# A change to a kernel

A Trainium2 kernel in Tile. Each change is traced through the code before it is run; then its result is given, and at the end why.

## The inputs

From the reference program:

~~~python
D_MODEL = 2048
BATCH = 1
SEQ = 256
DEPTH = 1
MEM_LEN = 256
ATT_HEADS = 8
HEAD_DIM = 128
ATT_WIDTH = ATT_HEADS * HEAD_DIM
IDX_HEADS = 16
IDX_DIM = 64
TOPK_MAX = 256
Q_BLOCK = 128
POOL_WINDOWS = (2, 4, 8, 16)
N_POOL = len(POOL_WINDOWS)
POOL_GROUP = 128
POOL_WIDTH = N_POOL * POOL_GROUP
MEM_HEADS = 4
MEM_WIDTH = MEM_HEADS * HEAD_DIM
N_BRANCH = 3
D_FF = 5632
ALPHA = (2 * DEPTH) ** 0.25
BETA = (8 * DEPTH) ** -0.25
LN_EPS = 1e-5
SPLIT_SIZES = (ATT_WIDTH, ATT_WIDTH, ATT_WIDTH, IDX_HEADS * IDX_DIM, IDX_DIM, IDX_HEADS, POOL_WIDTH, MEM_WIDTH, N_BRANCH * D_MODEL)
SPLIT_IDX = tuple(int(v) for v in np.cumsum(SPLIT_SIZES)[:-1])
D_IN = int(sum(SPLIT_SIZES))
kernel_name = "hybrid_dsa_pool_mem_macaron_deepnorm"
f32 = jnp.float32
_drawn_inputs = setup_inputs
def setup_inputs(seed: int = 0) -> dict:
    key = jax.random.key(seed)
    ks = jax.random.split(key, 21)
    L, D = DEPTH, D_MODEL
    def n(k, shape, scale):
        return jax.random.normal(k, shape, jnp.float32) * scale
    return {
        "x": n(ks[0], (BATCH, SEQ, D), 1.0),
        "mem": n(ks[1], (BATCH, MEM_LEN, D), 1.0),
        "w_ffn1_up": n(ks[2], (L, D, 2 * D_FF), D ** -0.5),
        "w_ffn1_down": n(ks[3], (L, D_FF, D), BETA * D_FF ** -0.5),
        "ln1_g": 1.0 + n(ks[4], (L, D), 0.02),
        "ln1_b": n(ks[5], (L, D), 0.02),
        "w_in": n(ks[6], (L, D, D_IN), D ** -0.5),
        "b_gate": n(ks[7], (L, N_BRANCH * D), 0.1),
        "w_mem_kv": n(ks[8], (L, D, 2 * MEM_WIDTH), D ** -0.5),
        "w_pool": n(ks[9], (L, N_POOL, POOL_GROUP, POOL_GROUP), POOL_GROUP ** -0.5),
        "pool_scale": 1.0 + n(ks[10], (L, POOL_WIDTH), 0.02),
        "w_br_att": n(ks[11], (L, ATT_WIDTH, D), ATT_WIDTH ** -0.5),
        "w_br_pool": n(ks[12], (L, POOL_WIDTH, D), POOL_WIDTH ** -0.5),
        "w_br_mem": n(ks[13], (L, MEM_WIDTH, D), MEM_WIDTH ** -0.5),
        "w_out": n(ks[14], (L, D, D), BETA * D ** -0.5),
        "ln2_g": 1.0 + n(ks[15], (L, D), 0.02),
        "ln2_b": n(ks[16], (L, D), 0.02),
        "w_ffn2_up": n(ks[17], (L, D, 2 * D_FF), D ** -0.5),
        "w_ffn2_down": n(ks[18], (L, D_FF, D), BETA * D_FF ** -0.5),
        "ln3_g": 1.0 + n(ks[19], (L, D), 0.02),
        "ln3_b": n(ks[20], (L, D), 0.02),
    }
def setup_inputs(seed=0):
    import zlib
    import numpy as np
    out = dict(_drawn_inputs(seed))
    spreads = {}
    factors = {'b_gate': 5.65,
     'pool_scale': 166.624,
     'ln2_g': 2.717,
     'ln2_b': 2.872,
     'ln3_g': 24.785,
     'ln3_b': 24.433,
     'mem': 4.005,
     'ln1_b': 3.775,
     'w_mem_kv': 3.942,
     'w_br_mem': 3.864,
     'w_br_att': 6.968}
    for name, (base, spread) in spreads.items():
        noise = np.random.default_rng([zlib.crc32(name.encode()), seed]).standard_normal(out[name].shape)
        drawn = base * np.exp(spread * noise) if base else spread * noise
        out[name] = __import__('jax').numpy.asarray(drawn.astype(out[name].dtype))
    for name, factor in factors.items():
        out[name] = (out[name] * factor).astype(out[name].dtype)
    return out
~~~

## The kernel

This version passes the check below.

~~~python
from contextlib import ExitStack
import numpy as np
import concourse.bass as bass
import concourse.tile as tile
from concourse import mybir
from concourse._compat import with_exitstack
F32 = mybir.dt.float32
F32R = mybir.dt.float32r
AF = mybir.ActivationFunctionType
ALU = mybir.AluOpType
AX = mybir.AxisListType
PSUM = bass.MemoryType.PSUM
DRAM = bass.MemoryType.DRAM
P = 128
SEQ = 256
D_MODEL = 2048
D_FF = 5632
KD = D_MODEL // P
KF = D_FF // P
NFF = D_FF // 512
ND = D_MODEL // 512
ATT_HEADS = 8
IDX_HEADS = 16
MEM_HEADS = 4
TOPK = 64
WINDOWS = (2, 4, 8, 16)
ALPHA = 2.0 ** 0.25
EPS = 1e-5
SCALE = P ** -0.5
BIG = 1e38
TAKEN = -3e38
W_CHUNKS = dict(q=(0, 1), k=(2, 3), v=(4, 5), qi=(6, 7), u=(8,), qm=(9,))
GL0 = 10
class Layer:
    def __init__(self, ctx, tc):
        self.tc, self.nc = tc, tc.nc
        pool = lambda name, **kw: ctx.enter_context(tc.tile_pool(name=name, bufs=1, **kw))
        self.sb = pool("sb")
        self.ps = pool("ps", space=PSUM)
        self.dram = pool("dram", space=DRAM)
        self.n = 0
    def tile(self, tag, shape, dt=F32, bufs=1):
        self.n += 1
        return self.sb.tile(shape, dt, name=f"{tag}_{self.n}", tag=tag, bufs=bufs)
    def page(self, dt=F32, tag="pg"):
        return self.tile(tag, [P, 1024], dt, 27 if tag == "pg" else 6)
    def pages(self, n, dt=F32R, tags=()):
        return [self.page(dt, tags[i] if i < len(tags) else "pg") for i in range(n)]
    def tmp(self, shape=(P, 512), dt=F32):
        return self.tile("tmp", list(shape), dt, 4)
    def acc(self):
        self.n += 1
        return self.ps.tile([P, 512], F32, name=f"acc_{self.n}", tag="acc", bufs=4)
    def tr(self):
        self.n += 1
        return self.ps.tile([P, 512], F32, name=f"tr_{self.n}", tag="tr", bufs=4)
    def split(self, h, l, src):
        self.nc.scalar.copy(h, src)
        self.nc.vector.tensor_sub(l, src, h.bitcast(F32))
    def split_scaled(self, h, l, src, scale):
        self.nc.scalar.activation(h, src, AF.Copy, scale=scale)
        self.nc.vector.scalar_tensor_tensor(l, src, scale, h.bitcast(F32), op0=ALU.mult, op1=ALU.subtract)
    def raw(self, shape=(P, 4, 512)):
        return self.tile("raw", list(shape), F32, 3)
    def load_w(self, src):
        raw = self.raw()
        self.nc.sync.dma_start(raw, src)
        out = []
        for i in range(2):
            h = self.tile("wh", [P, 2, 512], F32R, 4)
            l = self.tile("wl", [P, 2, 512], F32R, 4)
            self.split(h, l, raw[:, 2 * i:2 * i + 2, :])
            out.append((h, l))
        return out
    def gemm(self, act, w, groups, tail=0):
        nc = self.nc
        accs = [self.acc(), self.acc()]
        kts = 4 * groups
        def step(tt, kt, wh, wl):
            ah, al = act(kt, tt)
            for i, (a, b) in enumerate(((ah, wh), (ah, wl), (al, wh))):
                nc.tensor.matmul(accs[tt], lhsT=a, rhs=b, start=kt == 0 and i == 0, stop=kt == kts - 1 and i == 2)
        held = []
        for g in range(groups):
            ws = self.load_w(w[g])
            parts = [(4 * g + kk, ws[kk // 2][0][:, kk % 2, :], ws[kk // 2][1][:, kk % 2, :]) for kk in range(4)]
            if g >= groups - tail:
                held += parts
                continue
            for part in parts:
                for tt in range(2):
                    step(tt, *part)
        for tt in range(2):
            for part in held:
                step(tt, *part)
        return accs
    def act_pages(self, hp, lp):
        def act(kt, tt):
            s = slice((kt % 4) * 256 + tt * P, (kt % 4) * 256 + tt * P + P)
            return hp[kt // 4][:, s], lp[kt // 4][:, s]
        return act
    def transpose4(self, src):
        t = self.tr()
        for i in range(4):
            self.nc.tensor.transpose(t[:, i * P:(i + 1) * P], src[:, i * P:(i + 1) * P], self.ident)
        return t
    @staticmethod
    def part(page, tt):
        return page.rearrange("p (k t) -> p k t", k=4)[:, :, tt * P:(tt + 1) * P]
    def to_feature(self, src, hpage, lpage, tt, scale=None):
        t = self.transpose4(src).rearrange("p (k t) -> p k t", k=4)
        h, l = self.part(hpage, tt), self.part(lpage, tt)
        if scale is None:
            self.split(h, l, t)
        else:
            self.split_scaled(h, l, t, scale)
    def load_split_T(self, src, hp, lp):
        for i in range(2):
            raw = self.raw((P, 2, 1024))
            self.nc.sync.dma_start(raw, src[:, 8 * i:8 * i + 8, :].rearrange("p (a k) t -> p a (k t)", a=2))
            for j in range(2):
                self.split(hp[2 * i + j], lp[2 * i + j], raw[:, j, :])
    def ffn(self, xh, xl, w_up, w_down, resid, g, b, finish, before_last=None):
        nc = self.nc
        act = self.act_pages(xh, xl)
        hh, hl = [], []
        for j in range(NFF):
            a = self.gemm(act, w_up[j], 4)
            u = self.gemm(act, w_up[NFF + j], 4)
            ph, pl = self.page(F32R), self.page(F32R)
            for tt in range(2):
                t = self.tmp()
                nc.scalar.activation(t, a[tt], AF.Tanh, scale=0.5)
                nc.vector.scalar_tensor_tensor(t, t, 1.0, a[tt], op0=ALU.add, op1=ALU.mult)
                nc.vector.scalar_tensor_tensor(t, t, 0.25, u[tt], op0=ALU.mult, op1=ALU.mult)
                self.to_feature(t, ph, pl, tt)
            hh.append(ph)
            hl.append(pl)
        self.project_norm(self.act_pages(hh, hl), w_down, KF // 4, resid, g, b, finish, before_last)
    def project_norm(self, act, w, groups, resid, g, b, finish, before_last=None):
        nc = self.nc
        z = [self.page(tag="gt") for _ in range(ND)]
        gb = [self.page(tag="gt" if i < 2 else "pg") for i in range(ND)]
        stats = [self.tile("stats", [P, ND, 6], F32, 2) for _ in range(2)]
        for n in range(ND):
            s = slice(512 * n, 512 * n + 512)
            for tt in range(2):
                nc.gpsimd.dma_start(z[n][:, 512 * tt:512 * tt + 512], resid[tt * P:(tt + 1) * P, s])
            for i, v in enumerate((g, b)):
                nc.gpsimd.dma_start(gb[n][:, 512 * i:512 * i + 512],
                                    bass.AP(tensor=v.tensor, offset=v.offset + 512 * n, ap=[[0, P], [1, 512]]))
        for n in range(ND):
            if n == ND - 1 and before_last is not None:
                before_last()
            accs = self.gemm(act, w[n], groups, tail=2 if n == ND - 1 else 0)
            for tt in range(2):
                zz = z[n][:, 512 * tt:512 * tt + 512]
                nc.vector.scalar_tensor_tensor(zz, zz, ALPHA, accs[tt], op0=ALU.mult, op1=ALU.add)
                nc.vector.bn_stats(stats[tt][:, n, :], zz)
        sink = finish()
        for tt in range(2):
            with self.tc.high_priority():
                mv = self.tile("mv", [P, 8], F32, 2)
                nc.vector.bn_aggr(mv[:, 0:2], stats[tt])
                nc.vector.tensor_scalar(mv[:, 2:3], mv[:, 1:2], EPS, None, op0=ALU.add)
                nc.gpsimd.tensor_tensor(mv[:, 3:4], mv[:, 2:3], self.mhalf, op=ALU.pow)
                nc.vector.scalar_tensor_tensor(mv[:, 4:5], mv[:, 3:4], mv[:, 3:4], mv[:, 2:3],
                                               op0=ALU.mult, op1=ALU.mult)
                nc.vector.tensor_scalar(mv[:, 5:6], mv[:, 4:5], -0.5, 1.5, op0=ALU.mult, op1=ALU.add)
                nc.vector.tensor_mul(mv[:, 6:7], mv[:, 3:4], mv[:, 5:6])
                for n in range(ND):
                    zz = z[n][:, 512 * tt:512 * tt + 512]
                    nc.vector.scalar_tensor_tensor(zz, zz, mv[:, 0:1], gb[n][:, :512],
                                                   op0=ALU.subtract, op1=ALU.mult)
                    nc.vector.scalar_tensor_tensor(zz, zz, mv[:, 6:7], gb[n][:, 512:],
                                                   op0=ALU.mult, op1=ALU.add)
                    sink(tt, n, zz)
    def norm_to_feature(self, dram):
        def finish():
            hp = self.pages(ND)
            lp = self.pages(ND)
            self.out_pages = (hp, lp)
            def sink(tt, n, zz):
                self.to_feature(zz, hp[n], lp[n], tt)
                self.nc.gpsimd.dma_start(dram[tt * P:(tt + 1) * P, 512 * n:512 * n + 512], zz)
            return sink
        return finish
    def softmax(self, s, src, m):
        nc = self.nc
        st = self.tile("sm", [P, 4], F32, 4)
        nc.vector.tensor_reduce(st[:, 0:1], src, axis=AX.X, op=ALU.max, negate=True)
        nc.scalar.activation(s, src, AF.Exp, bias=st[:, 0:1], accum_out=st[:, 1:2])
        nc.vector.reciprocal(st[:, 2:3], st[:, 1:2])
        nc.vector.tensor_scalar(s, s, st[:, 2:3], None, op0=ALU.mult)
    def mm3(self, out, ah, al, bh, bl, start=True, stop=True):
        for i, (a, b) in enumerate(((ah, bh), (ah, bl), (al, bh))):
            self.nc.tensor.matmul(out, lhsT=a, rhs=b, start=start and i == 0, stop=stop and i == 2)
    def attend_heads(self, heads, qh, ql, kh, kl, vh, vl, oh, ol, base, causal, bias=None):
        nc = self.nc
        for i0 in range(0, heads, 2):
            o = self.tr()
            for i in (i0, i0 + 1):
                pt = self.tr()
                for tt in range(2):
                    m = P if causal and tt == 0 else 2 * P
                    qs = slice(i * 256 + tt * P, i * 256 + tt * P + P)
                    ks = slice(i * 256, i * 256 + m)
                    sc = self.tr()
                    self.mm3(sc[:, :m], qh[:, qs], ql[:, qs], kh[:, ks], kl[:, ks])
                    s = self.tile("s1", [P, 256], F32, 4)
                    if bias is not None:
                        dist, msel = bias
                        nc.vector.scalar_tensor_tensor(s[:, :m], dist[:, tt, :m], 2.0 ** -(base + i + 1), sc[:, :m],
                                                       op0=ALU.mult, op1=ALU.add)
                        nc.vector.tensor_tensor(s[:, :m], s[:, :m], msel[:, tt, :m], op=ALU.min)
                        self.softmax(s[:, :m], s[:, :m], m)
                    else:
                        self.softmax(s[:, :m], sc[:, :m], m)
                    for st in range(m // P):
                        c = (st * 2 + tt) * P
                        nc.tensor.transpose(pt[:, c:c + P], s[:, st * P:(st + 1) * P], self.ident)
                ph = self.tile("pt", [P, 2, 256], F32R, 2)
                pl = self.tile("pt", [P, 2, 256], F32R, 2)
                if causal:
                    for st in range(2):
                        self.split(ph[:, st, st * P:], pl[:, st, st * P:], pt[:, st * 384:st * 256 + 256])
                else:
                    self.split(ph.rearrange("p a t -> p (a t)"), pl.rearrange("p a t -> p (a t)"), pt)
                oo = o[:, (i - i0) * 256:(i - i0) * 256 + 256]
                for st in range(2):
                    t0 = P if causal and st else 0
                    vs = slice(st * 512 + i * P, st * 512 + i * P + P)
                    self.mm3(oo[:, t0:], vh[:, vs], vl[:, vs], ph[:, st, t0:], pl[:, st, t0:],
                             start=st == 0, stop=st == 1)
            c = slice(i0 * 256, i0 * 256 + 512)
            self.split(oh[:, c], ol[:, c], o)
@with_exitstack
def layer_kernel(ctx: ExitStack, tc: tile.TileContext, x, xT, memT, up1, down1, w_in, w_ki, w_wi, b_gate, w_kv, w_pool,
                 pool_scale, br_att, br_pool, br_mem, w_out, up2, down2, ln, consts, band_c, out):
    nc = tc.nc
    L = Layer(ctx, tc)
    L.ident = L.tile("ident", [P, P])
    nc.gpsimd.dma_start(L.ident, consts[:, 2048:2176])
    L.mhalf = L.tile("mhalf", [P, 1])
    nc.gpsimd.memset(L.mhalf, -0.5)
    pscale = L.tile("pscale", [P, 4])
    nc.gpsimd.dma_start(pscale, pool_scale)
    h1_d = L.dram.tile([SEQ, D_MODEL], F32, name="h1_d")
    h2_d = L.dram.tile([SEQ, D_MODEL], F32, name="h2_d")
    xh = L.pages(ND, tags=("gt",) * 3)
    xl = L.pages(ND, tags=("gt",) * 3)
    L.load_split_T(xT, xh, xl)
    mem = {}
    def load_mem():
        mem["h"], mem["l"] = L.pages(ND), L.pages(ND)
        L.load_split_T(memT, mem["h"], mem["l"])
    L.ffn(xh, xl, up1, down1, x, ln[0], ln[1], L.norm_to_feature(h1_d), load_mem)
    hh, hl = L.out_pages
    act = L.act_pages(hh, hl)
    def feature_chunk(accs, scale=None):
        ph, pl = L.page(F32R), L.page(F32R)
        for tt in range(2):
            t = L.tmp()
            if scale is None:
                nc.scalar.copy(t, accs[tt])
            else:
                nc.scalar.activation(t, accs[tt], AF.Copy, scale=scale)
            L.to_feature(t, ph, pl, tt)
        return ph, pl
    def token_chunk(accs):
        ph, pl = L.page(F32R), L.page(F32R)
        for tt in range(2):
            c = slice(512 * tt, 512 * tt + 512)
            L.split(ph[:, c], pl[:, c], accs[tt])
        return ph, pl
    mact = L.act_pages(mem["h"], mem["l"])
    km = feature_chunk(L.gemm(mact, w_kv[0], 4))
    vm = token_chunk(L.gemm(mact, w_kv[1], 4))
    def proj(name, i=0):
        return L.gemm(act, w_in[W_CHUNKS[name][i]], 4)
    dc = L.page()
    nc.gpsimd.dma_start(dc, consts[:, :1024])
    dist = dc[:, :512].rearrange("p (a s) -> p a s", a=2)
    cm = dc[:, 512:].rearrange("p (a s) -> p a s", a=2)
    kwh, kwl = L.pages(2), L.pages(2)
    raw = L.raw((P, 2, 1024))
    nc.sync.dma_start(raw, w_ki)
    for i in range(2):
        L.split(kwh[i], kwl[i], raw[:, i, :])
    rawi = L.tile("s1", [P, 256], F32, 4)
    nc.gpsimd.dma_start(rawi, w_wi)
    wih, wil = L.tile("s1", [P, 256], F32R, 4), L.tile("s1", [P, 256], F32R, 4)
    L.split(wih, wil, rawi)
    ki = L.page(F32R)
    nc.vector.memset(ki.bitcast(F32), 0.0)
    kt_ps = L.tr()
    for kt in range(KD):
        c = slice((kt % 8) * P, (kt % 8) * P + P)
        t = slice((kt % 4) * 256, (kt % 4) * 256 + 256)
        L.mm3(kt_ps[:, :256], kwh[kt // 8][:, c], kwl[kt // 8][:, c], hh[kt // 4][:, t], hl[kt // 4][:, t],
              start=kt == 0, stop=kt == KD - 1)
    for i in range(2):
        r, c = slice(64 * i, 64 * i + 64), slice(256 * i, 256 * i + 256)
        L.split(ki[r, c], ki[r, 512 + 256 * i:768 + 256 * i], kt_ps[r, :256])
    kih, kil = (ki[:, 512 * i:512 * i + 512].rearrange("p (a s) -> p a s", a=2) for i in range(2))
    wts = L.tile("wts", [P, 2, IDX_HEADS])
    for tt in range(2):
        wp = L.tr()
        for kt in range(KD):
            ah, al = act(kt, tt)
            c = slice(kt * IDX_HEADS, (kt + 1) * IDX_HEADS)
            L.mm3(wp[:, :IDX_HEADS], ah, al, wih[:, c], wil[:, c], start=kt == 0, stop=kt == KD - 1)
        nc.vector.tensor_scalar(wts[:, tt, :], wp[:, :IDX_HEADS], IDX_HEADS ** -0.5, None, op0=ALU.mult)
    sel = L.page()
    score = sel[:, :512].rearrange("p (a s) -> p a s", a=2)
    msel = sel[:, 512:].rearrange("p (a s) -> p a s", a=2)
    for ch in range(2):
        qih, qil = feature_chunk(proj("qi", ch))
        for i in range(4):
            for tt in range(2):
                m = P * (tt + 1)
                lg = L.tr()
                qs = slice(i * 256 + tt * P, i * 256 + tt * P + P)
                lgv = lg[:, :2 * m].rearrange("p (a s) -> p a s", a=2)
                L.mm3(lgv, qih[:, qs], qil[:, qs], kih[:, :, :m], kil[:, :, :m])
                rl = L.tmp()
                nc.scalar.activation(rl[:, :2 * m], lg[:, :2 * m], AF.Relu, scale=64 ** -0.5)
                for a in range(2):
                    hd = ch * 8 + i * 2 + a
                    if hd == 0:
                        nc.vector.tensor_scalar(score[:, tt, :m], rl[:, :m], wts[:, tt, 0:1], None, op0=ALU.mult)
                    else:
                        nc.vector.scalar_tensor_tensor(score[:, tt, :m], rl[:, a * m:a * m + m], wts[:, tt, hd:hd + 1],
                                                       score[:, tt, :m], op0=ALU.mult, op1=ALU.add)
    for tt in range(2):
        m = P * (tt + 1)
        work = score[:, tt, :m]
        nc.vector.tensor_tensor(work, work, cm[:, tt, :m], op=ALU.min)
        for r in range(TOPK // 8):
            m8 = L.tile("m8", [P, 8], F32, 2)
            nc.vector.max(m8, work)
            nc.vector.match_replace(work, m8, work, TAKEN)
        nc.vector.tensor_scalar(work, work, -2e38, 2 * BIG, op0=ALU.is_le, op1=ALU.mult)
        nc.vector.scalar_tensor_tensor(msel[:, tt, :m], work, -BIG, cm[:, tt, :m], op0=ALU.add, op1=ALU.min)
    qm = feature_chunk(proj("qm"), SCALE)
    mh, ml = L.page(F32R), L.page(F32R)
    L.attend_heads(MEM_HEADS, *qm, *km, *vm, mh, ml, 0, False)
    u = token_chunk(proj("u"))
    rc = L.page()
    nc.gpsimd.dma_start(rc, consts[:, 1024:2048])
    band = [L.page(F32R), L.page(F32R)]
    raw = L.raw((P, 2, 1024))
    nc.gpsimd.dma_start(raw, band_c)
    for i in range(2):
        nc.vector.tensor_copy(band[i], raw[:, i, :])
    raw = L.tmp()
    nc.gpsimd.dma_start(raw, w_pool)
    wph, wpl = L.tmp(dt=F32R), L.tmp(dt=F32R)
    L.split(wph, wpl, raw)
    ph, pl = L.page(F32R), L.page(F32R)
    for g in range(4):
        ps = L.tr()
        for st in range(2):
            for i in range(2):
                nc.tensor.matmul(ps[:, st * P:256], lhsT=u[i][:, st * 512 + g * P:st * 512 + g * P + P],
                                 rhs=band[st][:, g * 256 + st * P:g * 256 + 256],
                                 start=st == 0 and i == 0, stop=st == 1 and i == 1)
        pooled = L.tile("s1", [P, 256], F32, 4)
        nc.vector.tensor_mul(pooled, ps[:, :256], rc[:, g * 256:g * 256 + 256])
        qh, ql = L.tile("s1", [P, 256], F32R, 4), L.tile("s1", [P, 256], F32R, 4)
        L.split(qh, ql, pooled)
        mx = L.tr()
        L.mm3(mx[:, :256], wph[:, g * P:g * P + P], wpl[:, g * P:g * P + P], qh, ql)
        c = slice(g * 256, g * 256 + 256)
        L.split_scaled(ph[:, c], pl[:, c], mx[:, :256], pscale[:, g:g + 1])
    gates = {}
    def gate(c):
        for br in range(3):
            n = br * ND + c
            accs = L.gemm(act, w_in[GL0 + n], 4)
            bg = L.tmp()
            nc.gpsimd.dma_start(bg, bass.AP(tensor=b_gate.tensor, offset=b_gate.offset + 512 * n, ap=[[0, P], [1, 512]]))
            gt = gates[br, c] = L.page(tag="gt")
            for tt in range(2):
                s = gt[:, 512 * tt:512 * tt + 512]
                nc.vector.tensor_add(s, accs[tt], bg)
                nc.scalar.activation(s, s, AF.Tanh, scale=0.5)
    ah, al = L.pages(2), L.pages(2)
    def attend(hf):
        q = feature_chunk(proj("q", hf), SCALE)
        k = feature_chunk(proj("k", hf))
        v = token_chunk(proj("v", hf))
        L.attend_heads(4, *q, *k, *v, ah[hf], al[hf], 4 * hf, True, (dist, msel))
    attend(0)
    gate(0)
    attend(1)
    gate(1)
    yh, yl = [], []
    def branch(c):
        acts = ((L.act_pages(ah, al), br_att, 2), (L.act_pages([ph], [pl]), br_pool, 1),
                (L.act_pages([mh], [ml]), br_mem, 1))
        for br, (a, w, groups) in enumerate(acts):
            accs = L.gemm(a, w[c], groups)
            gt = gates[br, c]
            for tt in range(2):
                s = gt[:, 512 * tt:512 * tt + 512]
                nc.vector.scalar_tensor_tensor(s, s, 1.0, accs[tt], op0=ALU.add, op1=ALU.mult)
        yh.append(L.page(F32R))
        yl.append(L.page(F32R))
        for tt in range(2):
            g = [gates[br, c][:, 512 * tt:512 * tt + 512] for br in range(3)]
            nc.vector.tensor_add(g[0], g[0], g[1])
            nc.vector.tensor_add(g[0], g[0], g[2])
            L.to_feature(g[0], yh[c], yl[c], tt, 0.5)
    branch(0)
    gate(2)
    branch(1)
    gate(3)
    branch(2)
    branch(3)
    L.project_norm(L.act_pages(yh, yl), w_out, 4, h1_d, ln[2], ln[3], L.norm_to_feature(h2_d))
    def finish():
        def sink(tt, n, zz):
            nc.sync.dma_start(out[tt * P:(tt + 1) * P, 512 * n:512 * n + 512], zz)
        return sink
    L.ffn(*L.out_pages, up2, down2, h2_d, ln[4], ln[5], finish)
def _w(a):
    k, n = a.shape
    return np.ascontiguousarray(a.reshape(k // 512, 4, P, n // 512, 512).transpose(3, 0, 2, 1, 4))
def _t(a):
    return np.ascontiguousarray(a.T.reshape(-1, P, a.shape[0]).transpose(1, 0, 2))
def _constants():
    f = np.float32
    pos = np.arange(SEQ)
    dist = pos[None, :] - pos[:, None]
    tiles = lambda a: a.reshape(2, P, SEQ).transpose(1, 0, 2).reshape(P, 2 * SEQ)
    cnt = np.minimum(pos[None, :] + 1, np.array(WINDOWS)[:, None])
    rc = np.broadcast_to((f(1.0) / cnt.astype(f)).reshape(1, -1), (P, 4 * SEQ))
    consts = np.concatenate([tiles(dist).astype(f), tiles(np.where(dist <= 0, BIG, -BIG)).astype(f), rc,
                             np.eye(P, dtype=f)], axis=1)
    band = np.stack([((dist <= 0) & (dist > -w)).T * 1.0 for w in WINDOWS])
    band -= np.eye(SEQ)[None] * cnt[:, None, :]
    band = band.reshape(4, 2, P, SEQ).transpose(2, 1, 0, 3).reshape(P, 2, 4 * SEQ)
    return np.ascontiguousarray(consts, dtype=f), np.ascontiguousarray(band, dtype=f)
def kernel(x, mem, w_ffn1_up, w_ffn1_down, ln1_g, ln1_b, w_in, b_gate, w_mem_kv, w_pool, pool_scale, w_br_att,
           w_br_pool, w_br_mem, w_out, ln2_g, ln2_b, w_ffn2_up, w_ffn2_down, ln3_g, ln3_b):
    import concourse.bacc as bacc
    from concourse.bass_utils import run_bass_kernel_spmd
    consts, band = _constants()
    wi = np.asarray(w_in)[0]
    ki = wi[:, 4096:4160]
    rows = lambda a: np.ascontiguousarray(a.reshape(KD, P, -1).transpose(1, 0, 2))
    arrays = dict(
        x=np.ascontiguousarray(np.asarray(x)[0]),
        xT=_t(np.asarray(x)[0]),
        memT=_t(np.asarray(mem)[0]),
        up1=_w(np.asarray(w_ffn1_up)[0]),
        down1=_w(np.asarray(w_ffn1_down)[0]),
        w_in=_w(np.concatenate([wi[:, :4096], wi[:, 4176:]], axis=1)),
        w_ki=rows(np.concatenate([ki, ki], axis=1)).reshape(P, 2, 1024),
        w_wi=rows(wi[:, 4160:4176]).reshape(P, 256),
        b_gate=np.ascontiguousarray(np.asarray(b_gate)[0]),
        w_kv=_w(np.asarray(w_mem_kv)[0]),
        w_pool=np.ascontiguousarray(np.asarray(w_pool)[0].transpose(1, 0, 2)).reshape(P, 512),
        pool_scale=np.ascontiguousarray(np.asarray(pool_scale)[0].reshape(4, P).T),
        br_att=_w(np.asarray(w_br_att)[0]),
        br_pool=_w(np.asarray(w_br_pool)[0]),
        br_mem=_w(np.asarray(w_br_mem)[0]),
        w_out=_w(np.asarray(w_out)[0]),
        up2=_w(np.asarray(w_ffn2_up)[0]),
        down2=_w(np.asarray(w_ffn2_down)[0]),
    )
    for n, a in zip(("g1", "b1", "g2", "b2", "g3", "b3"), (ln1_g, ln1_b, ln2_g, ln2_b, ln3_g, ln3_b)):
        arrays[n] = np.ascontiguousarray(np.asarray(a)[0])
    arrays["consts"], arrays["band"] = consts, band
    nc = bacc.Bacc("TRN2", target_bir_lowering=False, num_devices=1)
    aps = {n: nc.dram_tensor(f"in_{n}", a.shape, mybir.dt.from_np(a.dtype), kind="ExternalInput").ap()
           for n, a in arrays.items()}
    out = nc.dram_tensor("out_0", (SEQ, D_MODEL), F32, kind="ExternalOutput").ap()
    with tile.TileContext(nc) as tc:
        layer_kernel(tc, aps["x"], aps["xT"], aps["memT"], aps["up1"], aps["down1"], aps["w_in"], aps["w_ki"],
                     aps["w_wi"], aps["b_gate"], aps["w_kv"], aps["w_pool"], aps["pool_scale"], aps["br_att"],
                     aps["br_pool"], aps["br_mem"], aps["w_out"], aps["up2"], aps["down2"],
                     [aps[n] for n in ("g1", "b1", "g2", "b2", "g3", "b3")], aps["consts"], aps["band"], out)
    r = run_bass_kernel_spmd(nc, [{f"in_{n}": a for n, a in arrays.items()}], core_ids=[0])
    return r.results[0]["out_0"].reshape(1, SEQ, D_MODEL)
~~~

## The check

Each version is built for the chip and then run in the instruction-level simulator with its race detector on. The run must end, and the outputs must be finite and agree with the reference within bounds. A version can fail by a data race, a semaphore race, a deadlock, NaN or inf, wrong values, a read of memory that it has not written, or a refusal by the build. The simulator fills memory that was never written with NaN and refuses most reads of bytes that still belong to an earlier tile. Tile gives a tile its slot at its first write; tiles of one tag take their slots in the order in which the code first writes them, while other ready work may be reordered; a deadlock over slots is found when the kernel is built. The race detector takes semaphore waits and drains, with what follows from them, as order. Queue order serves between TensorE's matmuls and transposes, except in the row-tile case below; on another engine it does not order a compute instruction's write after an earlier compute instruction's read, whatever the distance. It also counts as data races, when nothing orders them, two engines on one PSUM bank and 32-partition quadrant, reads included; two matmuls from different row tiles of one tiling mode into one bank and quadrant; and two Pool instructions in which different Q7 cores both read or both write the same 16 partitions, the cores being counted from each operand's start partition. A wait on an engine's compute instruction covers its earlier compute instructions. Most reads of SBUF or PSUM bytes last written under another tensor's name are refused, padding included.

## Change 1, to the kernel above

~~~diff
--- before.py
+++ after.py
@@ -62,17 +62,24 @@
         self.nc.vector.scalar_tensor_tensor(l, src, scale, h.bitcast(F32), op0=ALU.mult, op1=ALU.subtract)
     def raw(self, shape=(P, 4, 512)):
         return self.tile("raw", list(shape), F32, 3)
-    def load_w(self, src):
+    def load_w(self, src, paged=False, cut=False):
         raw = self.raw()
-        self.nc.sync.dma_start(raw, src)
+        if cut:
+            for i in range(2):
+                self.nc.sync.dma_start(raw[:, 2 * i:2 * i + 2, :], src[:, 2 * i:2 * i + 2, :])
+        else:
+            self.nc.sync.dma_start(raw, src)
         out = []
         for i in range(2):
-            h = self.tile("wh", [P, 2, 512], F32R, 4)
-            l = self.tile("wl", [P, 2, 512], F32R, 4)
+            if paged:
+                h, l = (self.page(F32R).rearrange("p (k n) -> p k n", k=2) for _ in range(2))
+            else:
+                h = self.tile("wh", [P, 2, 512], F32R, 4)
+                l = self.tile("wl", [P, 2, 512], F32R, 4)
             self.split(h, l, raw[:, 2 * i:2 * i + 2, :])
             out.append((h, l))
         return out
-    def gemm(self, act, w, groups, tail=0):
+    def gemm(self, act, w, groups, head=0, tail=0, before=None):
         nc = self.nc
         accs = [self.acc(), self.acc()]
         kts = 4 * groups
@@ -82,17 +89,20 @@
                 nc.tensor.matmul(accs[tt], lhsT=a, rhs=b, start=kt == 0 and i == 0, stop=kt == kts - 1 and i == 2)
         held = []
         for g in range(groups):
-            ws = self.load_w(w[g])
+            if before is not None:
+                before(g)
+            ws = self.load_w(w[g], paged=g >= groups - tail and g < groups - 2, cut=before is not None and g == 0)
             parts = [(4 * g + kk, ws[kk // 2][0][:, kk % 2, :], ws[kk // 2][1][:, kk % 2, :]) for kk in range(4)]
-            if g >= groups - tail:
-                held += parts
+            held += parts
+            if g < head - 1 or groups > g + 1 > groups - tail:
                 continue
-            for part in parts:
-                for tt in range(2):
-                    step(tt, *part)
-        for tt in range(2):
-            for part in held:
+            if g == head - 1 or g >= groups - tail:
+                order = [(tt, part) for tt in range(2) for part in held]
+            else:
+                order = [(tt, part) for part in held for tt in range(2)]
+            for tt, part in order:
                 step(tt, *part)
+            held = []
         return accs
     def act_pages(self, hp, lp):
         def act(kt, tt):
@@ -114,18 +124,19 @@
             self.split(h, l, t)
         else:
             self.split_scaled(h, l, t, scale)
-    def load_split_T(self, src, hp, lp):
-        for i in range(2):
-            raw = self.raw((P, 2, 1024))
-            self.nc.sync.dma_start(raw, src[:, 8 * i:8 * i + 8, :].rearrange("p (a k) t -> p a (k t)", a=2))
-            for j in range(2):
-                self.split(hp[2 * i + j], lp[2 * i + j], raw[:, j, :])
-    def ffn(self, xh, xl, w_up, w_down, resid, g, b, finish, before_last=None):
+    def load_split_T(self, src, hp, lp, i, cuts=1):
+        raw = self.raw((P, 1024))
+        n = 1024 // cuts
+        for j in range(cuts):
+            c = slice(j * n, j * n + n)
+            self.nc.scalar.dma_start(raw[:, c], src[:, 4 * i:4 * i + 4, :].rearrange("p k t -> p (k t)")[:, c])
+            self.split(hp[i][:, c], lp[i][:, c], raw[:, c])
+    def ffn(self, xh, xl, w_up, w_down, resid, g, b, finish, before_last=None, before=None):
         nc = self.nc
         act = self.act_pages(xh, xl)
         hh, hl = [], []
         for j in range(NFF):
-            a = self.gemm(act, w_up[j], 4)
+            a = self.gemm(act, w_up[j], 4, head=2 if j == 0 and before is None else 0, before=before if j == 0 else None)
             u = self.gemm(act, w_up[NFF + j], 4)
             ph, pl = self.page(F32R), self.page(F32R)
             for tt in range(2):
@@ -136,8 +147,9 @@
                 self.to_feature(t, ph, pl, tt)
             hh.append(ph)
             hl.append(pl)
-        self.project_norm(self.act_pages(hh, hl), w_down, KF // 4, resid, g, b, finish, before_last)
-    def project_norm(self, act, w, groups, resid, g, b, finish, before_last=None):
+        self.project_norm(self.act_pages(hh, hl), w_down, KF // 4, resid, g, b, finish, before_last,
+                          tail=4 if before_last is None else 2)
+    def project_norm(self, act, w, groups, resid, g, b, finish, before_last=None, tail=4):
         nc = self.nc
         z = [self.page(tag="gt") for _ in range(ND)]
         gb = [self.page(tag="gt" if i < 2 else "pg") for i in range(ND)]
@@ -152,7 +164,7 @@
         for n in range(ND):
             if n == ND - 1 and before_last is not None:
                 before_last()
-            accs = self.gemm(act, w[n], groups, tail=2 if n == ND - 1 else 0)
+            accs = self.gemm(act, w[n], groups, tail=tail if n == ND - 1 else 0)
             for tt in range(2):
                 zz = z[n][:, 512 * tt:512 * tt + 512]
                 nc.vector.scalar_tensor_tensor(zz, zz, ALPHA, accs[tt], op0=ALU.mult, op1=ALU.add)
@@ -235,7 +247,7 @@
             c = slice(i0 * 256, i0 * 256 + 512)
             self.split(oh[:, c], ol[:, c], o)
 @with_exitstack
-def layer_kernel(ctx: ExitStack, tc: tile.TileContext, x, xT, memT, up1, down1, w_in, w_ki, w_wi, b_gate, w_kv, w_pool,
+def layer_kernel(ctx: ExitStack, tc: tile.TileContext, x, xT, memT, up1, down1, w_in, w_kw, b_gate, w_kv, w_pool,
                  pool_scale, br_att, br_pool, br_mem, w_out, up2, down2, ln, consts, band_c, out):
     nc = tc.nc
     L = Layer(ctx, tc)
@@ -249,12 +261,14 @@
     h2_d = L.dram.tile([SEQ, D_MODEL], F32, name="h2_d")
     xh = L.pages(ND, tags=("gt",) * 3)
     xl = L.pages(ND, tags=("gt",) * 3)
-    L.load_split_T(xT, xh, xl)
     mem = {}
     def load_mem():
         mem["h"], mem["l"] = L.pages(ND), L.pages(ND)
-        L.load_split_T(memT, mem["h"], mem["l"])
-    L.ffn(xh, xl, up1, down1, x, ln[0], ln[1], L.norm_to_feature(h1_d), load_mem)
+        for i in range(ND):
+            L.load_split_T(memT, mem["h"], mem["l"], i)
+    def load_x(g):
+        L.load_split_T(xT, xh, xl, g, 2 if g == 0 else 1)
+    L.ffn(xh, xl, up1, down1, x, ln[0], ln[1], L.norm_to_feature(h1_d), load_mem, load_x)
     hh, hl = L.out_pages
     act = L.act_pages(hh, hl)
     def feature_chunk(accs, scale=None):
@@ -284,33 +298,38 @@
     cm = dc[:, 512:].rearrange("p (a s) -> p a s", a=2)
     kwh, kwl = L.pages(2), L.pages(2)
     raw = L.raw((P, 2, 1024))
-    nc.sync.dma_start(raw, w_ki)
+    nc.sync.dma_start(raw, w_kw)
     for i in range(2):
         L.split(kwh[i], kwl[i], raw[:, i, :])
-    rawi = L.tile("s1", [P, 256], F32, 4)
-    nc.gpsimd.dma_start(rawi, w_wi)
-    wih, wil = L.tile("s1", [P, 256], F32R, 4), L.tile("s1", [P, 256], F32R, 4)
-    L.split(wih, wil, rawi)
     ki = L.page(F32R)
     nc.vector.memset(ki.bitcast(F32), 0.0)
-    kt_ps = L.tr()
+    kw_ps = L.tr()
     for kt in range(KD):
         c = slice((kt % 8) * P, (kt % 8) * P + P)
         t = slice((kt % 4) * 256, (kt % 4) * 256 + 256)
-        L.mm3(kt_ps[:, :256], kwh[kt // 8][:, c], kwl[kt // 8][:, c], hh[kt // 4][:, t], hl[kt // 4][:, t],
+        L.mm3(kw_ps[:, :256], kwh[kt // 8][:, c], kwl[kt // 8][:, c], hh[kt // 4][:, t], hl[kt // 4][:, t],
               start=kt == 0, stop=kt == KD - 1)
+    kw = L.tile("s1", [P, 256], F32, 4)
+    nc.scalar.copy(kw, kw_ps[:, :256])
+    kwsh, kwsl = L.tile("s1", [P, 256], F32R, 4), L.tile("s1", [P, 256], F32R, 4)
+    L.split(kwsh[:64, :], kwsl[:64, :], kw_ps[:64, :256])
+    both = L.tile("both", [64, P], F32R)
+    for i in range(2):
+        nc.vector.tensor_copy(both[:, 64 * i:64 * i + 64], L.ident[:64, :64])
+    kb_ps = L.tr()
+    for i, v in enumerate((kwsh, kwsl)):
+        nc.tensor.matmul(kb_ps[:, 256 * i:256 * i + 256], lhsT=both, rhs=v[:64, :], start=True, stop=True)
     for i in range(2):
         r, c = slice(64 * i, 64 * i + 64), slice(256 * i, 256 * i + 256)
-        L.split(ki[r, c], ki[r, 512 + 256 * i:768 + 256 * i], kt_ps[r, :256])
+        nc.scalar.copy(ki[r, c], kb_ps[r, :256])
+        nc.vector.tensor_copy(ki[r, 512 + 256 * i:768 + 256 * i], kb_ps[r, 256:])
     kih, kil = (ki[:, 512 * i:512 * i + 512].rearrange("p (a s) -> p a s", a=2) for i in range(2))
     wts = L.tile("wts", [P, 2, IDX_HEADS])
+    wt_ps = L.tr()
     for tt in range(2):
-        wp = L.tr()
-        for kt in range(KD):
-            ah, al = act(kt, tt)
-            c = slice(kt * IDX_HEADS, (kt + 1) * IDX_HEADS)
-            L.mm3(wp[:, :IDX_HEADS], ah, al, wih[:, c], wil[:, c], start=kt == 0, stop=kt == KD - 1)
-        nc.vector.tensor_scalar(wts[:, tt, :], wp[:, :IDX_HEADS], IDX_HEADS ** -0.5, None, op0=ALU.mult)
+        nc.tensor.transpose(wt_ps[:, tt * P:tt * P + P], kw[:, tt * P:tt * P + P], L.ident)
+        nc.vector.tensor_scalar(wts[:, tt, :], wt_ps[:, tt * P + 64:tt * P + 64 + IDX_HEADS], IDX_HEADS ** -0.5, None,
+                                op0=ALU.mult)
     sel = L.page()
     score = sel[:, :512].rearrange("p (a s) -> p a s", a=2)
     msel = sel[:, 512:].rearrange("p (a s) -> p a s", a=2)
@@ -448,7 +467,6 @@
     from concourse.bass_utils import run_bass_kernel_spmd
     consts, band = _constants()
     wi = np.asarray(w_in)[0]
-    ki = wi[:, 4096:4160]
     rows = lambda a: np.ascontiguousarray(a.reshape(KD, P, -1).transpose(1, 0, 2))
     arrays = dict(
         x=np.ascontiguousarray(np.asarray(x)[0]),
@@ -457,8 +475,7 @@
         up1=_w(np.asarray(w_ffn1_up)[0]),
         down1=_w(np.asarray(w_ffn1_down)[0]),
         w_in=_w(np.concatenate([wi[:, :4096], wi[:, 4176:]], axis=1)),
-        w_ki=rows(np.concatenate([ki, ki], axis=1)).reshape(P, 2, 1024),
-        w_wi=rows(wi[:, 4160:4176]).reshape(P, 256),
+        w_kw=rows(np.concatenate([wi[:, 4096:4160]] + [wi[:, 4160:4176]] * 4, axis=1)).reshape(P, 2, 1024),
         b_gate=np.ascontiguousarray(np.asarray(b_gate)[0]),
         w_kv=_w(np.asarray(w_mem_kv)[0]),
         w_pool=np.ascontiguousarray(np.asarray(w_pool)[0].transpose(1, 0, 2)).reshape(P, 512),
@@ -478,8 +495,7 @@
            for n, a in arrays.items()}
     out = nc.dram_tensor("out_0", (SEQ, D_MODEL), F32, kind="ExternalOutput").ap()
     with tile.TileContext(nc) as tc:
-        layer_kernel(tc, aps["x"], aps["xT"], aps["memT"], aps["up1"], aps["down1"], aps["w_in"], aps["w_ki"],
-                     aps["w_wi"], aps["b_gate"], aps["w_kv"], aps["w_pool"], aps["pool_scale"], aps["br_att"],
+        layer_kernel(tc, aps["x"], aps["xT"], aps["memT"], aps["up1"], aps["down1"], aps["w_in"], aps["w_kw"], aps["b_gate"], aps["w_kv"], aps["w_pool"], aps["pool_scale"], aps["br_att"],
                      aps["br_pool"], aps["br_mem"], aps["w_out"], aps["up2"], aps["down2"],
                      [aps[n] for n in ("g1", "b1", "g2", "b2", "g3", "b3")], aps["consts"], aps["band"], out)
     r = run_bass_kernel_spmd(nc, [{f"in_{n}": a for n, a in arrays.items()}], core_ids=[0])
~~~

### Trace

1. Hunks in order.
- `load_w`: gains `paged` (weight halves go to tag "pg" instead of "wh"/"wl") and `cut` (two DMAs into one "raw").
- `gemm`: gains `head`, `tail`, `before`, and a new hold and flush rule over the PSUM tag "acc".
- `load_split_T`: one "raw" of [P,1024] per feature page, DMA issued from `nc.scalar`, optional cuts.
- `ffn`, `project_norm`: pass `head=2`, `before`, and `tail` 4 or 2.
- `load_mem`: four `load_split_T` calls where there were two. `load_x` runs inside the first gemm.
- Indexer: `w_ki` and `w_wi` merge into `w_kw`; new tiles `kw`, `kwsh`, `kwsl`, `both`; tr tiles `kw_ps`, `kb_ps`, `wt_ps`.
- Host arrays and the `layer_kernel` call follow.

2. Flush rule in `gemm`. Plain case, groups=4, head=0, tail=0: `g < head - 1` is g < -1, false; `4 > g+1 > 4` is false. Each group runs at once, then `held = []`. For tail=2, groups=11: g=8 gives 11>9>9, false, so it runs; g=9 gives 11>10>9, so it holds; g=10 gives 11>11, false, and flushes 8 parts per tt. For tail=4, groups=4: g=0..2 hold and g=3 flushes 16 parts. For head=2: g=0 holds and g=1 flushes. In each case kt=0 is issued first and kt=kts-1 last for each accumulator, so start and stop stay right.

3. Slots of "wh"/"wl", 4 each. With tail=4 the last two groups use 2+2 of each tag. The earlier held ones are paged: 2 groups × 2 halves × 2 = 8 pages. With head=2, two groups hold exactly 4 of each, flushed before the third needs any. These counts fit.

4. Paged weights in the second `ffn`: at n=3, hh/hl are 22 pages and the "pg" part of `gb` is 2, so 3 are free. The first paged tile comes at g=7, after groups 0..6 have made their last reads of hh[0..6] and hl[0..6], which frees 14 pages. 17 free against 8 needed is enough. For `w_out`: yh/yl 8, gb 2, paged 8, total 18 of 27. Enough too.

5. `load_x` at the start. `before(0)` writes xh[0], xl[0] in two cuts, then the weight "raw" follows. "raw" alternates x0, w0, x1, w1, and each drains by its own split. xh[3], xl[3] take 2 free "pg" slots and the rest take the six "gt" slots. All xh/xl pages of group g are written before the steps of group g. `src[:, 4*i:4*i+4, :].rearrange("p k t -> p (k t)")` merges contiguous dims: 4×256=1024. Nothing here stalls.

6. `load_mem` in the first `ffn`. Question: does cutting the load into four raws hold up the three "raw" slots? The call stands before the last gemm: `if n == ND - 1 and before_last is not None: before_last()`. So in "raw" tag order the four memory raws M0..M3 come before the weight raws of n=3.

7. Pages at that point. hh and hl: `ph, pl = self.page(F32R), self.page(F32R)` for NFF=11, hence 22 in "pg". `gb = [self.page(tag="gt" if i < 2 else "pg") ...]` gives 2 more, written by DMA earlier in the code and read only in the final normalisation. z takes four "gt" and gb two "gt". xh[3], xl[3] are dead after j=10. Live: 24 of 27, so 3 are free.

8. M0 loads; mem h[0] and l[0] take 2 slots; M0 is released. M1 loads; `h` of its split takes h[1], the 27th slot. `l` = l[1] has no slot, so `tensor_sub(l, src, ...)` from M1 is pending and M1 stays live. M2 loads into another raw slot and M3 into the third; neither can be split, since h[2] stands behind l[1] in "pg" order. All three raw slots are now M1, M2, M3.

9. What could free a page? hh/hl pages end with their reads in the gemm of n=3, since each n reads all 11 groups. That gemm's first `load_w` needs a "raw", fourth in line behind M1..M3. The gb pages end only after `finish`, past that gemm. Could the n=3 weight raw overtake M3? Tiles of one tag are first written in code order, so it cannot. Could an n=2 release help? Gemm n=2 still leaves every hh page with a reader at n=3. The cycle is closed: l[1] waits for an hh page, hh[0] for a matmul of n=3, that matmul for its weights' raw, that raw for M1, and M1 for l[1].

10. The removed form used two raws, each feeding two pages pairs. M0 covered h[0], l[0], h[1], l[1] and M1 the rest, so at most two raw slots were held and the third kept feeding weights. That is the margin that the new split into four uses up. The count in step 8 therefore does not clash with the passing kernel.

11. Indexer. `w_kw` has 64 + 4×16 = 128 columns, so `rows` gives 16×128 = 2048, reshaped to (P,2,1024). kw_ps rows 0..63 are ki and rows 64..79 the head weights. `kwsh[:64]`/`kwsl[:64]` are written before `v[:64, :]` reads them. `both` is two 64×64 identities, so kb_ps holds the high part in columns 0..255 and the low part in 256..511, on all 128 partitions. `ki` off-blocks keep the memset zeros. wt_ps column tt*128+64 holds head 0 by token. All of `kw` is written by `nc.scalar.copy` before the transposes. Both groups in kb_ps start and stop separately, the second with disjoint columns after the first has ended. The values agree.

12. Space: pg 110592, gt 24576, tmp 8192, raw 24576, wh and wl 32768, s1 4096, pt 4096, ident 512, `both` 512 and small tiles 640 (padded to 32 bytes): 210560 bytes. The Trainium skill's SBUF page gives about 208 KiB usable, 212992. It fits. `nc.scalar.dma_start` is a hardware-descriptor DMA, which the DMA page allows for a plain load; the PSUM reads are by ScalarE and VectorE only.

13. Weighing: tracing meets no illegal operand and the space suffices. The slot cycle of steps 8 and 9 rests on tag order and counts alone, so it should arise on every schedule, and is found as the kernel is built, before any value is computed. The forecast is a deadlock over "raw" and "pg" in `load_mem`.

Verdict before the run: it deadlocks (chance of passing: 4 in 100).

### Result

The version deadlocked.

~~~text
DeadlockException: Deadlock detected!
Tile pg_752_4570 (needed by I-4580, InstTensorTensor from kernel.py::59) is waiting for a slot of tag 'pg' of pool 'sb' (bufs=27); all of that tag's slots are held by pg_110_675, pg_111_676, pg_160_975, pg_161_976, pg_210_1275, pg_211_1276, pg_260_1575, pg_261_1576, pg_310_1875, pg_311_1876, pg_360_2175, pg_361_2176, pg_410_2475, pg_411_2476, pg_460_2775, pg_461_2776, pg_510_3075, pg_511_3076, pg_560_3375, pg_561_3376, pg_572_3405, pg_573_3406, pg_60_375, pg_61_376, pg_747_4565, pg_748_4566, pg_751_4569.
Tile raw_761_4591 (needed by I-4592, InstDMACopy from kernel.py::71) is waiting for a slot of tag 'raw' of pool 'sb' (bufs=3); all of that tag's slots are held by raw_756_4577, raw_757_4581, raw_758_4585.
If the tiles on a line above must be live at the same time, raise bufs= for their tag or give some of them another tag.
  line 497, in kernel: with tile.TileContext(nc) as tc:
~~~

## Trying a fix

Step 9 found this cycle: pg_752 is its l[1], raw_756, raw_757 and raw_758 its M1 to M3, and raw_761 the weight raw of n=3. A repair must keep M3 from standing ahead of raw_761, as the passing kernel's two memory raws did.

~~~diff
--- before.py
+++ after.py
@@ -265,9 +265,10 @@
     def load_mem():
         mem["h"], mem["l"] = L.pages(ND), L.pages(ND)
-        for i in range(ND):
+        for i in range(ND - 1):
             L.load_split_T(memT, mem["h"], mem["l"], i)
     def load_x(g):
         L.load_split_T(xT, xh, xl, g, 2 if g == 0 else 1)
     L.ffn(xh, xl, up1, down1, x, ln[0], ln[1], L.norm_to_feature(h1_d), load_mem, load_x)
+    L.load_split_T(memT, mem["h"], mem["l"], ND - 1)
     hh, hl = L.out_pages
     act = L.act_pages(hh, hl)
~~~

M0 drains into two of the three free pages; M1 and M2 may wait, leaving one raw for weights. Groups 0 and 1 of n=3 then free four pages, against three still needed. The last memory page comes after `L.ffn`: with 2 gb, 6 memory and 8 output pages before it, 18 of 27 serve. No tile grows. The remaining risk is a fault in the indexer or in the paged tails that the build never reached. Chance of passing: 86 in 100.

The patched version passed the check.

The pass, not run on a chip, confirms that the patch cures the cycle; the indexer and paged tails were not tested alone. It gives up the place of the fourth pair of memory pages ahead of the n=3 weights. "A repair must keep M3 from standing ahead of raw_761" is too strong: two larger raws in `load_mem`, the fourth pair included, would also leave one slot for weights, as in the passing kernel.

## Why change 1 failed

The rule, which the check states, is that tiles of one tag are first written in code order, and that a deadlock over slots is found when the kernel is built. M3 therefore takes the third slot before raw_761 can have one, and M1, M2 and M3 each keep their slot until their own splits have run.

Before the change two [P,2,1024] raws carried the memory. At most two of the three slots were stuck, and the third fed the matmuls that free pages.

On a chip. The build stops while the instructions are being ordered, so no program exists and nothing reaches a chip.

The trace in hindsight. The forecast was right, and steps 8 and 9 decided it: the message lists the tiles that they name. Step 10's account of the two larger raws fits `for i in range(2)` in the old loader. Step 1 errs in two details: `gemm` already had `tail=0`, and the old `load_mem` made one `load_split_T` call, which itself loaded two raws. Neither slip bears on the forecast. The patched version leaves the flush rule, paged weights, `load_x` and indexer as the change wrote them, so its pass supports what the trace says of them without proving it. The trace named no second fault, and the run showed none.

To carry over. When a preload is cut into more staging tiles, count the destination slots free at that point. If the other slots that the preload needs are freed only by later work that needs the same staging tag, check that the stuck staging tiles stay fewer than its bufs.
